# A change to a kernel

A Trainium2 kernel in raw Bass. Each change is traced through the code before it is run; then its result is given, and at the end why.

## The inputs

From the reference program:

~~~python
D_MODEL = 1024
BATCH = 1
SEQ = 1024
DEPTH = 1
N_MEM = 256
HEAD_DIM = 64
N_DIL_HEADS = 8
N_FOX_HEADS = 8
DIL_WIDTH = N_DIL_HEADS * HEAD_DIM
FOX_WIDTH = N_FOX_HEADS * HEAD_DIM
MIX_WIDTH = DIL_WIDTH + FOX_WIDTH
IN_WIDTH = 3 * DIL_WIDTH + 3 * FOX_WIDTH + N_FOX_HEADS
DIL_CONFIGS = ((128, 1), (512, 4), (2048, 16))
BLOCK = 128
N_XATTN_HEADS = 4
XATTN_HEAD_DIM = D_MODEL // N_XATTN_HEADS
D_FF = 4 * D_MODEL
EPS = 1e-6
NEG = -1e30
kernel_name = "hybrid_dilated_fox_block"
_drawn_inputs = setup_inputs
def setup_inputs(seed: int = 0) -> dict:
    key = jax.random.key(seed)
    ks = jax.random.split(key, 16)
    f32 = jnp.float32
    def w(k, shape):
        return jax.random.normal(k, shape, f32) * shape[0] ** -0.5
    def gain(k):
        return 1.0 + 0.05 * jax.random.normal(k, (D_MODEL,), f32)
    return {
        "x": jax.random.normal(ks[0], (BATCH, SEQ, D_MODEL), f32),
        "mem": jax.random.normal(ks[1], (BATCH, N_MEM, D_MODEL), f32),
        "g_mix": gain(ks[2]),
        "w_in": w(ks[3], (D_MODEL, IN_WIDTH)),
        "b_forget": 0.1 * jax.random.normal(ks[4], (N_FOX_HEADS,), f32),
        "w_out": w(ks[5], (MIX_WIDTH, D_MODEL)),
        "g_xattn": gain(ks[6]),
        "g_mem": gain(ks[7]),
        "w_xq": w(ks[8], (D_MODEL, N_XATTN_HEADS * XATTN_HEAD_DIM)),
        "w_xk": w(ks[9], (D_MODEL, N_XATTN_HEADS * XATTN_HEAD_DIM)),
        "w_xv": w(ks[10], (D_MODEL, N_XATTN_HEADS * XATTN_HEAD_DIM)),
        "w_xo": w(ks[11], (N_XATTN_HEADS * XATTN_HEAD_DIM, D_MODEL)),
        "g_mlp": gain(ks[12]),
        "w_up": w(ks[13], (D_MODEL, D_FF)),
        "w_down": w(ks[14], (D_FF, D_MODEL)),
        "g_final": gain(ks[15]),
    }
def setup_inputs(seed=0):
    import zlib
    import numpy as np
    out = dict(_drawn_inputs(seed))
    spreads = {}
    factors = {'b_forget': 2.707, 'g_xattn': 8.0, 'g_mem': 7.854, 'g_mlp': 6.335}
    for name, (base, spread) in spreads.items():
        noise = np.random.default_rng([zlib.crc32(name.encode()), seed]).standard_normal(out[name].shape)
        drawn = base * np.exp(spread * noise) if base else spread * noise
        out[name] = __import__('jax').numpy.asarray(drawn.astype(out[name].dtype))
    for name, factor in factors.items():
        out[name] = (out[name] * factor).astype(out[name].dtype)
    return out
~~~

## The kernel

This version passes the check below. Parts that the changes do not touch are left out, as marked.

~~~python
import math
from contextlib import ExitStack
import numpy as np
import concourse.bass as bass
from concourse import mybir
P = 128
T = 1024
D = 1024
KT = D // P
TT = T // P
HALF = 512
N_MEM = 256
MT = N_MEM // P
HEAD = 64
PAIRS = 8
STEPS = 16
# ... lines 17 to 22 left out
GATE_COL = 6 * PAIRS // 2 * P
KB = 1024
V_, Q_, K_, GATE_ = range(4)
PAIR_TILES = ((V_, 0), (V_, 1), (Q_, 0), (K_, 0), (Q_, 1), (K_, 1))
FIRST_TILES = ((V_, 0), (Q_, 0), (K_, 0), (GATE_, 0), (GATE_, 1), (V_, 1), (Q_, 1), (K_, 1))
PRODUCTS = 3 * KT
Q_TILES = ((0, 0), (1, 0), (0, 3), (0, 1), (1, 3), (1, 1), (0, 2), (1, 2))
N_Q_TILES = len(Q_TILES)
STEP = tuple((h, 2 * i + odd) for h, i in Q_TILES for odd in range(2))
KEY_BLOCKS = tuple(qb + 1 for _, qb in STEP)
S_BLOCKS = 15
PT_BLOCKS = 22
PT_SIZE = tuple(4 * i + 3 for _, i in Q_TILES)
def pt_start(j):
    return 0 if j % 2 == 0 else PT_BLOCKS - PT_SIZE[j]
def gaps():
    room = []
# ... lines 40 to 53 stand in the diff
            order.append(("QK", u + 1))
        order.append(("T", u))
        if u in VT_STEPS and has_next:
            order.append(("VT", VT_STEPS.index(u)))
        if u == STEPS - 1:
# ... lines 59 to 65 stand in the diff
            complete = None
        upto = round(total * sum(room[:u + 1]) / sum(room))
        while done < upto:
            j, r0 = divmod(done, PRODUCTS)
            r1 = min(PRODUCTS, r0 + upto - done)
            order.append(("G", j, r0, r1))
            if r1 == PRODUCTS:
                if complete is not None:
                    order.append(("tile", complete))
                complete = j
            done += r1 - r0
# ... lines 77 to 89 stand in the diff
X_STEPS = [("S", 0), ("S", 1), ("N", 0), ("S", 2), ("N", 1), ("Q",), ("N", 2),
           ("T", 0), ("T", 1), ("S", 3), ("S", 4), ("N", 3),
           ("T", 2), ("O", 0, 0), ("N", 4), ("S", 5),
           ("T", 3), ("O", 0, 1), ("N", 5), ("S", 6),
           ("T", 4), ("O", 1, 0), ("N", 6), ("S", 7),
# ... lines 95 to 103 stand in the diff
    f32, f32r = mybir.dt.float32, mybir.dt.float32r
    ALU, ACT, AX = mybir.AluOpType, mybir.ActivationFunctionType, mybir.AxisListType
    x_t = x[0].rearrange("(t p) d -> t p d", p=P)
    out_t = out[0].rearrange("(t p) d -> t p d", p=P)
    mem_t = mem[0].rearrange("(t p) d -> t p d", p=P)
    def k_rows(w):
        return w.rearrange("(k p) n -> p k n", p=P)
    w_in_k, w_out_k, w_xq_k, w_xk_k, w_xv_k, w_xo_k, w_up_k = map(
        k_rows, (w_in, w_out, w_xq, w_xk, w_xv, w_xo, w_up))
    bias_rows = nc.dram_tensor("bias_rows", (2 * PAIRS, 8, T), f32).ap()
    y_rows = nc.dram_tensor("y_rows", (PAIRS, P, T), f32).ap()
    inv_rows = nc.dram_tensor("inv_rows", (PAIRS, 2 * TT, P), f32).ap()
    base = 16 * KB + 448
    def at(name, shape, dt, kb):
        return nc.alloc_sbuf_tensor_at(name, shape, dt, offset=base + int(kb * KB))
    act_hi = at("act_hi", [P, KT, T], f32r, 0)
    act_lo = at("act_lo", [P, KT, T], f32r, 32)
# ... lines 121 to 128 left out
    rstd = at("rstd", [P, 2], f32, 96.9375)
    x_max = at("x_max", [P, 3, X_HEADS], f32, 97)
    x_neg = at("x_neg", [P, 3, X_HEADS], f32, 97.0625)
    x_sum = at("x_sum", [P, 3, X_HEADS], f32, 97.125)
    x_inv = at("x_inv", [P, 3, X_HEADS], f32, 97.1875)
    b_col = at("b_col", [8, 1], f32, 97.25)
    row_sum = [at(f"row_sum{i}", [P, P], f32, kb) for i, kb in enumerate((97.375, 93.5))]
    slot_kb = [98, 106, 114, 134, 142, 150, 158, 166]
    w_hi = [at(f"w_hi{i}", [P, 1024], f32r, kb) for i, kb in enumerate(slot_kb)]
    w_lo = [at(f"w_lo{i}", [P, 1024], f32r, kb + 4) for i, kb in enumerate(slot_kb)]
    raw = [at(f"raw{i}", [P, 1024], f32, 122 + 4 * i) for i in range(2)]
    sets = [[134 + 32 * a + 16 * h for h in range(2)] for a in range(2)]
    qhl = [[at(f"qhl{a}{h}", [P, T], f32r, sets[a][h]) for h in range(2)] for a in range(2)]
    khh = [[at(f"khh{a}{h}", [P, T], f32r, sets[a][h] + 4) for h in range(2)] for a in range(2)]
    qb_ = [[at(f"qb{a}{h}", [HEAD + 4, T], f32r, sets[a][h] + 8) for h in range(2)] for a in range(2)]
    klb = [[at(f"klb{a}{h}", [HEAD + 4, T], f32r, sets[a][h] + 12) for h in range(2)] for a in range(2)]
    V = [at(f"V{a}", [P, TT, 2, P], f32r, kb) for a, kb in enumerate((198, 114))]
# ... lines 146 to 158 stand in the diff
    gate_hi = at("gate_hi", [P, 1024], f32r, 182)
    gate_lo = at("gate_lo", [P, 1024], f32r, 186)
    gate_z = at("gate_z", [8, T], f32, 190)
    gate_e = at("gate_e", [8, T], f32, 194)
    cum = at("cum", [8, T], f32, 174)
    cum_hi = at("cum_hi", [8, T], f32r, 166)
    cum_lo = at("cum_lo", [8, T], f32r, 170)
    a_hn = [at(f"a_hn{i}", [P, D], f32, 166 + 4 * i) for i in range(2)]
    a_gain = at("a_gain", [P, D], f32, 174)
    c_hn = [at(f"c_hn{i}", [P, D], f32, 174 + 4 * i) for i in range(2)]
    c_gain = at("c_gain", [P, D], f32, 182)
    x_hn = [at(f"x_hn{i}", [P, D], f32, kb) for i, kb in enumerate((186, 202))]
    x_gain = at("x_gain", [P, D], f32, 198)
    m_gain = at("m_gain", [P, D], f32, 186)
    m_in = at("m_in", [P, D], f32, 130)
    mT_hi = at("mT_hi", [P, KT, N_MEM], f32r, 190)
    mT_lo = at("mT_lo", [P, KT, N_MEM], f32r, 198)
# ... lines 176 to 186 left out
    with ExitStack() as ctx:
        def sem(name):
            return ctx.enter_context(nc.semaphore(name))
        psS = [ctx.enter_context(nc.psum_tensor(f"psS{i}", [P, 1024], f32)) for i in range(2)]
        psG = [ctx.enter_context(nc.psum_tensor(f"psG{i}", [P, HALF], f32)) for i in range(2)]
        psO = ctx.enter_context(nc.psum_tensor("psO", [P, 2, HALF], f32))
        psX = [psS[0][:], psS[1][:], psO[:].rearrange("p a n -> p (a n)")]
# ... lines 194 to 206 left out
        gate_lo_done = sem("gate_lo_done")
        gate_act = sem("gate_act")
        gate_dve = sem("gate_dve")
        cum_stored = sem("cum_stored")
        bias_loaded = [sem(f"bias_loaded{i}") for i in range(2)]
        mask_loaded = sem("mask_loaded")
        hi_done = sem("hi_done")
        lo_done = sem("lo_done")
        tile_done = sem("tile_done")
        tile_out = sem("tile_out")
        qk_done = sem("qk_done")
        vt_done = sem("vt_done")
        vt_hi = sem("vt_hi")
        vt_out = sem("vt_out")
        qk_hi = sem("qk_hi")
        raw_gate = sem("raw_gate")
        max_gate = sem("max_gate")
# ... lines 224 to 229 stand in the diff
        o_low_out = sem("o_low_out")
# ... lines 231 to 241 stand in the diff
        n_sq = sem("n_sq")
        n_var = sem("n_var")
        n_std = sem("n_std")
        n_chain = sem("n_chain")
        n_hn = sem("n_hn")
        n_tr = sem("n_tr")
        n_hi = sem("n_hi")
        n_lo = sem("n_lo")
        sx_done = sem("sx_done")
        sx_max = sem("sx_max")
        sx_neg = sem("sx_neg")
        sx_exp = sem("sx_exp")
        sx_inv = sem("sx_inv")
        sx_norm = sem("sx_norm")
        sx_tr = sem("sx_tr")
        sx_pT = sem("sx_pT")
        hi_out = sem("hi_out")
# ... lines 259 to 263 left out
        def pt_places(part, u):
            first, n, even = pt_start(u // 2), KEY_BLOCKS[u], 1 - u % 2
            return part[:, first + even:first + even + 2 * n - 1:2, :]
        def S_of(u):
            n = KEY_BLOCKS[u % STEPS]
# ... lines 269 to 273 left out
        B_BLOCKS = 3 * PAIRS
# ... lines 275 to 298 left out
        def sums_region():
            return psS[0][0:2 * TT, HALF:HALF + P]
        def v_region(region):
            return psS[region][:, HALF:2 * HALF].rearrange("p (b h d) -> p b h d", h=2, d=HEAD)
        def out_bank(t):
            if t in (2, 3, 4, 5):
                return psS[(t - 2) // 2][:, (t % 2) * HALF:(t % 2 + 1) * HALF]
# ... lines 306 to 311 left out
        def _(sp):
            def gain(i, dst, g):
                sp.dma_start(dst[:], g.rearrange("(a d) -> a d", a=1).to_broadcast([P, D])).then_inc(gain_loaded[i], 16)
            def raw_pair(p, j, col=None):
                src = w_in_k[:, :, bass.ds(col, P)] if col is not None else pair_cols(w_in_k, p, j)
                if not isinstance(p, int) or 3 * p + j:
                    sp.wait_ge(lo_done, p * 3 + j)
                    sp.sem_inc(raw_gate, 1)
# ... lines 320 to 348 left out
            for r, src in ((4, cum_hi[:].bitcast(f32)), (5, cum_lo[:].bitcast(f32)), (2, gate_z[:]), (3, gate_e[:])):
                sp.dma_start(bias_rows[PAIRS:2 * PAIRS, r, :], src).then_inc(cum_stored, 16)
# ... lines 351 to 365 left out
                        sp.wait_ge(max_done, p * 16 + 16)
                        sp.dma_start(mask[:], masks_c[bass.ds(turn, 1), :, :].rearrange("o p n -> (o p) n")).then_inc(mask_loaded, 16)
            with sp.Fori(0, 3) as it:
                for par in range(2):
                    pair_loads(it, it * 2 + par, par)
            pair_loads(3, 6, 0)
            def two_rows(w, half, i):
                return w[:, 2 * i:2 * i + 2, half * HALF:(half + 1) * HALF]
            def rows(r):
                return r[:].rearrange("p (k n) -> p k n", n=HALF)
            def cols(r):
                return r[:].rearrange("p (k n) -> p k n", n=P)
            def out_block(m):
                if m == 4:
                    sp.wait_ge(pv_done, PAIRS * N_Q_TILES)
                else:
                    before = max([n for n in range(m) if raw_of(n)[0] == raw_of(m)[0]], default=-1)
# ... lines 383 to 396 stand in the diff
            out_block(0)
            for k in range(PAIRS - 1):
                y_load(k)
                if k in (1, 3, 6):
                    out_block({1: 1, 3: 2, 6: 3}[k])
            out_block(5)
            out_block(4)
            y_load(PAIRS - 1)
            for t in range(TT):
                if t == 0:
                    sp.wait_ge(pv_done, PAIRS * N_Q_TILES)
                sp.dma_start(X[:, t, :], x_t[t]).then_inc(x_loaded[t], 16)
            gain(2, m_gain, g_mem)
            sp.dma_start(m_in[:], mem_t[0]).then_inc(m_loaded[0], 16)
            out_block(6)
            out_block(7)
            gain(1, c_gain, g_xattn)
# ... lines 414 to 419 left out
            for m in range(8):
                raw_block(C_XO + m, m % 2, two_rows(w_xo_k, m // 4, m % 4), rows)
                if m == 5:
                    sp.wait_ge(tile_done, G_XO)
                    gain(3, x_gain, g_mlp)
            with sp.Fori(0, GROUPS) as g:
                for i in range(8):
                    if i < 4:
                        raw_block(g * 8 + (C_MLP + i), i % 2, w_up_k[:, :, bass.ds(g * HALF + i * P, P)], cols)
                    else:
                        raw_block(g * 8 + (C_MLP + i), i % 2, w_down[bass.ds(g * HALF + (i - 4) * P, P), :], lambda r: r[:])
            sp.wait_ge(tile_done, G_MLP + (GROUPS - 1) * MLP_TILES + 8)
            gain(4, f_gain, g_final)
            for t in range(TT):
                sp.wait_ge(n_hn, N_F + t + 1)
                sp.dma_start(out_t[t], f_hn[t % 2][:]).then_inc(out_stored[t % 2], 16)
            for i in range(2):
# ... lines 437 to 444 stand in the diff
                    if kind == "PV":
# ... lines 446 to 465 stand in the diff
            pair_pool(6, 0, True)
            pair_pool(7, 1, False)
            y_scale(PAIRS - 1)
        @block.tensor
        def _(pe):
            def split_products(dst, parts, last_inc=None):
                n = len(parts)
                for k, (sh, sl, mh, ml) in enumerate(parts):
                    nc.tensor.matmul(dst, sh, mh, start=(k == 0), stop=False)
                    nc.tensor.matmul(dst, sh, ml, start=False, stop=False)
                    mm = nc.tensor.matmul(dst, sl, mh, start=False, stop=(k == n - 1))
                return mm
            def col_block(slot_hi, slot_lo, k):
                return slot_hi[:, k * P:(k + 1) * P], slot_lo[:, k * P:(k + 1) * P]
            def proj(j, chunk, half, r0, r1, slots):
                for r in range(r0, r1):
                    k, part = divmod(r, 3)
                    hi, lo = col_block(*slots[chunk], k)
                    mh = act_hi[:, k, half * HALF:(half + 1) * HALF]
                    ml = act_lo[:, k, half * HALF:(half + 1) * HALF]
# ... lines 486 to 489 left out
            def scores(par, h, qb, u):
                n = (qb + 1) * P
                rows_q = slice(qb * P, (qb + 1) * P)
                for c in range(0, n, HALF):
                    dst = psS[u % 2][:, c:min(n, c + HALF)]
# ... lines 495 to 498 left out
            def v_transposes(i, region):
                for b in range(4):
                    c = (4 * i + b) * P
                    mm = nc.tensor.transpose(psS[region][:, HALF + b * P:HALF + (b + 1) * P], vT[:, c:c + P], ident[:])
                mm.then_inc(vt_done, 1)
            def norm_tr(n, src):
# ... lines 505 to 507 left out
                for k in range(KT):
                    mm = nc.tensor.transpose(psS[n % 2][:, k * P:(k + 1) * P], src[:, k * P:(k + 1) * P], ident[:])
# ... lines 510 to 534 left out
            def out_product(t, r):
                k, part = divmod(r, 3)
                tok, cs = slice(t * P, (t + 1) * P), slice((k % 2) * HALF, (k % 2 + 1) * HALF)
                hi, lo = w_hi[OUT_SLOTS[k // 2]][:, cs], w_lo[OUT_SLOTS[k // 2]][:, cs]
                a, b = ((act_hi, hi), (act_hi, lo), (act_lo, hi))[part]
                return nc.tensor.matmul(out_bank(t), a[:, k, tok], b, start=(r == 0), stop=(r == PRODUCTS - 1))
            def early_products(t, r0, r1):
                for r in range(r0, r1):
                    if t == 0 and r % 3 == 0:
                        pe.wait_ge(y_lo, r // 3 + 1)
                    if t == 0 and r % 6 == 0:
                        pe.wait_ge(lo_done, B_BLOCKS + C_OUT + r // 6 + 1)
                    if r == 0:
                        pe.wait_ge(tile_out, body_tile(PAIRS - 1, -1))
                    out_product(t, r)
            def pair_pe(p, par, has_next):
                for ev in pair_steps(has_next):
                    kind, u = ev[0], ev[1]
                    h, qb = STEP[u % STEPS]
                    if kind == "T":
                        pe.wait_ge(exp_done, p * 16 + (u + 1))
                        for b in range(qb + 1):
                            mm = nc.tensor.transpose(psS[u % 2][:, b * P:(b + 1) * P], S_of(u)[:, b * P:(b + 1) * P], ident[:])
# ... lines 558 to 564 stand in the diff
                            scores(1 - par, 0, 0, u)
                        else:
                            if u == 4:
                                pe.wait_ge(tile_out, body_tile(p, -1))
                            elif u == VT_STEPS[0] + 2 and has_next:
                                pe.wait_ge(vt_out, p * 2 + 3)
                            elif u == VT_STEPS[1] + 2 and has_next:
# ... lines 572 to 578 stand in the diff
                    elif kind == "VT":
                        pe.wait_ge(tile_out, body_tile(p, u))
                        v_transposes(u, 0)
                    elif kind == "G":
                        j, r0, r1 = ev[1:]
                        chunk, half = PAIR_TILES[j]
                        if r0 == 0:
                            pe.wait_ge(tile_out, body_tile(p, j - 2))
                            if half == 0:
                                pe.wait_ge(lo_done, p * 3 + (3 + chunk + 1))
                        slot = pair_slot(par, chunk)
                        proj(j, 0, half, r0, r1, [(w_hi[slot], w_lo[slot])])
                    elif kind == "PV":
                        (h, i), first = Q_TILES[u], pt_start(u)
                        if u == 0:
                            pe.wait_ge(vt_out, p * 2 + 2)
                        pe.wait_ge(pT_lo_done, p * 16 + (2 * u + 2))
                        if u >= 2:
                            pe.wait_ge(o_out, p * N_Q_TILES + (u - 1))
                        for b in range(2 * i + 2):
                            n = 1 if b == 2 * i + 1 else 2
                            places = slice(first + 2 * b, first + 2 * b + n)
                            for part in (pT_hi, pT_lo):
                                mm = nc.tensor.matmul(psO[:, u % 2, 0:n * P], V[par][:, b, h, :],
                                                      part[:, places, :].rearrange("p b n -> p (b n)"),
                                                      start=(b == 0 and part is pT_hi), stop=(n == 1 and part is pT_lo))
# ... lines 605 to 614 left out
            def token_tile(psum, t, slots4):
                parts = []
                for k in range(KT):
# ... lines 618 to 620 left out
                    parts.append((act_hi[:, k, tok], act_lo[:, k, tok], w_hi[i][:, cs], w_lo[i][:, cs]))
# ... lines 622 to 633 left out
            pe.wait_ge(inv_done, PAIRS)
            for t in (2, 3, 4, 5):
                early_products(t, 0, Y_PRODUCTS)
            pe.wait_ge(y_lo, PAIRS)
            for t in range(TT):
                if t >= 6:
                    pe.wait_ge(tile_out, G_OUT + t - 5)
                for r in range(Y_PRODUCTS if t < 6 else 0, PRODUCTS):
# ... lines 642 to 680 left out
            def q_tile(i, half, bank):
                tok = slice(half * HALF, (half + 1) * HALF)
                split_products(psG[bank][:], [(*col_block(w_hi[X_SLOTS[i]], w_lo[X_SLOTS[i]], k), act_hi[:, k, tok], act_lo[:, k, tok])
# ... lines 684 to 706 left out
            def x_transposes(t):
                pe.wait_ge(sx_norm, t + 1)
                for b in range(2 * X_HEADS):
                    h, c = divmod(b, 2)
# ... lines 711 to 723 left out
            for ev in X_STEPS:
                if ev[0] == "S":
                    x_scores(ev[1])
                elif ev[0] == "T":
                    x_transposes(ev[1])
                elif ev[0] == "O":
                    x_outputs(*ev[1:])
                elif ev[0] == "Q":
# ... lines 732 to 734 left out
            def mlp_group(g):
                for j in range(8):
                    half, c = divmod(j, 4)
# ... lines 738 to 744 left out
                    split_products(psG[j % 2][:], [(*col_block(w_hi[MLP_SLOTS[c]], w_lo[MLP_SLOTS[c]], k), act_hi[:, k, tok], act_lo[:, k, tok])
# ... lines 746 to 762 left out
        def _(act):
            def split_hi(dst, src, sem_, *waits):
                for s_, v in waits:
                    act.wait_ge(s_, v)
                nc.scalar.activation(dst, src, ACT.Copy).then_inc(sem_, 1)
# ... lines 768 to 777 left out
            def norm_hi(n, dst):
                act.wait_ge(n_tr, n + 1)
                nc.scalar.activation(dst, psS[n % 2][:].rearrange("p (k t) -> p k t", t=P), ACT.Copy).then_inc(n_hi, 1)
            def act_tile(t):
                return act_hi[:, :, t * P:(t + 1) * P]
# ... lines 783 to 794 left out
            def qk_hi_out(j, chunk, half, a):
                tok = slice(half * HALF, (half + 1) * HALF)
                for h in range(2):
# ... lines 798 to 800 left out
                    for dst in places:
                        e = nc.scalar.activation(dst, src, ACT.Copy, scale=1.0 / math.sqrt(HEAD) if chunk == Q_ else 1.0)
# ... lines 803 to 816 left out
            def exp_step(u, value, par):
                act.wait_ge(max_done, value)
                h, qb = STEP[u % STEPS]
                at_ = h * TT + qb
                nc.scalar.activation(S_of(u), S_of(u), ACT.Exp, bias=row_max[:, u % 2:u % 2 + 1], scale=-1.0,
                                     accum_out=row_sum[par][:, at_:at_ + 1]).then_inc(exp_done, 1)
            def v_hi(i, a, region, value):
                act.wait_ge(vt_done, value)
                nc.scalar.activation(V[a][:, 4 * i:4 * i + 4, :, 0:HEAD], v_region(region), ACT.Copy).then_inc(vt_hi, 1)
            for i in range(2):
                v_hi(i, 0, i, i + 1)
            exp_step(0, 1, 0)
            act.wait_ge(cum_stored, 64)
            def block_hi(m, slot, value=None, i=None):
                if m is not None:
                    i, n = raw_of(m)
                    value = 16 * n
                act.wait_ge(rawC[i], value)
# ... lines 835 to 849 stand in the diff
                            m = OUT_STEPS.index(u)
                            block_hi(C_OUT + m, OUT_SLOTS[m])
                    elif kind == "Y":
                        y_hi_out(u)
                    elif kind == "VT":
                        v_hi(u, 1 - par, 0, p * 2 + (u + 3))
                    elif kind == "PV":
                        act.wait_ge(pv_done, p * N_Q_TILES + (u + 1))
                        nc.scalar.activation(o_low[:], psO[HEAD:P, u % 2, 0:2 * P], ACT.Copy).then_inc(o_low_out, 1)
                    elif kind == "last":
                        act.wait_ge(tile_done, body_tile(p, -1))
                        qk_hi_out(LAST, *PAIR_TILES[LAST], par)
                    elif kind == "tile" and PAIR_TILES[u][0] != V_ and u != LAST:
                        act.wait_ge(tile_done, body_tile(p, u))
                        qk_hi_out(u, *PAIR_TILES[u], 1 - par)
                    ahead = SPLIT_AT.get((kind, u))
                    if ahead and has_next and (splits or ahead < 3):
                        act.wait_ge(tile_done, body_tile(p, {1: -1, 2: 1, 3: 4}[ahead]))
                        split_hi(w_hi[pair_slot(par, ahead)][:], raw[0][:], hi_done, (rawB, p * 48 + 16 * (ahead + 2)))
            with act.Fori(0, 3) as it:
                for par in range(2):
                    pair_act(it * 2 + par, par, True, True)
            pair_act(6, 0, True, False)
            pair_act(7, 1, False, False)
            y_hi_out(PAIRS - 1)
            for m in range(4, 8):
                if m < 6:
                    act.wait_ge(y_lo, PAIRS - 5 + m)
# ... lines 878 to 926 left out
            def x_pT(t):
# ... lines 928 to 932 left out
                nc.scalar.activation(pTx[q % 2][:, :, o:o + P], psX[t % 3].rearrange("p (b t) -> p b t", t=P), ACT.Copy).then_inc(sx_pT, 1)
            def x_out(q, part):
                for h in (2 * part, 2 * part + 1):
                    g = G_PV + X_HEADS * q + h
                    act.wait_ge(tile_done, g + 1)
                    nc.scalar.activation(act_hi[:, 2 * h:2 * h + 2, q * 256:(q + 1) * 256],
                                         psG[g % 2][:].rearrange("p (j t) -> p j t", j=2), ACT.Copy).then_inc(hi_out, 1)
            for ev in X_STEPS:
                if ev[0] == "S":
                    x_exp(ev[1])
                elif ev[0] == "T":
                    x_pT(ev[1])
                elif ev[0] == "O":
                    x_out(*ev[1:])
                elif ev[0] == "Q":
# ... lines 948 to 960 left out
            def mlp_group(g, first, last):
                for j in range(8):
                    half, c = divmod(j, 4)
# ... lines 964 to 967 left out
                    nc.scalar.activation(a_hi[:, c, half * HALF:(half + 1) * HALF], r_ff[:, j % 2, :], ACT.Copy).then_inc(hi_out, 1)
# ... lines 969 to 988 left out
        def _(dve):
            def lo_part(dst, src, hi, sem_):
                nc.vector.tensor_tensor(dst, src, hi.bitcast(f32), ALU.subtract).then_inc(sem_, 1)
            def norm_var(n):
                i = slice(n % 2, n % 2 + 1)
                dve.wait_ge(n_sq, n + 1)
                nc.vector.tensor_scalar(var[:, i], sum_sq[:, i], 1.0 / D, EPS, ALU.mult, ALU.add).then_inc(n_var, 1)
            def norm_scale(n, src, dst, gain_t, *waits):
# ... lines 997 to 1000 left out
                nc.vector.scalar_tensor_tensor(newt[:, 0, i], rstd0[:, i], rstd0[:, i], var[:, i], ALU.mult, ALU.mult).then_inc(n_chain, 1)
                dve.wait_ge(n_chain, 4 * n + 2)
                nc.vector.tensor_scalar(newt[:, 1, i], newt[:, 0, i], -0.5, 1.5, ALU.mult, ALU.add).then_inc(n_chain, 1)
                dve.wait_ge(n_chain, 4 * n + 3)
                nc.vector.tensor_tensor(rstd[:, i], rstd0[:, i], newt[:, 1, i], ALU.mult).then_inc(n_chain, 1)
# ... lines 1006 to 1008 left out
                nc.vector.scalar_tensor_tensor(dst[:], src, rstd[:, i], gain_t[:], ALU.mult, ALU.mult).then_inc(n_hn, 1)
            def norm_lo(n, dst_lo, dst_hi):
                dve.wait_ge(n_hi, n + 1)
                lo_part(dst_lo, psS[n % 2][:].rearrange("p (k t) -> p k t", t=P), dst_hi, n_lo)
            def act_tile(a, t):
                return a[:, :, t * P:(t + 1) * P]
            def block_lo(n, slot, src, places=None):
                dve.wait_ge(hi_done, n + 1)
                hi, lo = places or (w_hi[slot], w_lo[slot])
                lo_part(lo[:], src[:], hi[:], lo_done)
            def later_lo(m, slot):
                block_lo(B_BLOCKS + m, slot, raw[raw_of(m)[0]])
            def tile_rest(j, chunk, half, a, hi_count):
# ... lines 1022 to 1024 left out
                else:
                    dve.wait_ge(qk_hi, hi_count)
                    for h in range(2):
                        src = psG[j % 2][h * HEAD:(h + 1) * HEAD, :]
                        if chunk == Q_:
                            e = nc.vector.scalar_tensor_tensor(qhl[a][h][HEAD:P, tok], src, 1.0 / math.sqrt(HEAD),
                                                               qhl[a][h][0:HEAD, tok].bitcast(f32), ALU.mult, ALU.subtract)
                        else:
                            e = nc.vector.tensor_tensor(klb[a][h][0:HEAD, tok], src, khh[a][h][0:HEAD, tok].bitcast(f32),
                                                        ALU.subtract)
                    e.then_inc(tile_out, 1)
            nc.vector.memset(gate_raw[:], 0.0).then_inc(gate_zeroed, 1)
            for t in range(TT + 2):
# ... lines 1038 to 1045 left out
                if t >= 2:
                    norm_lo(t - 2, act_tile(act_lo, t - 2), act_tile(act_hi, t - 2))
# ... lines 1048 to 1054 left out
            lo_part(gate_lo[:], gate_raw[:], gate_hi[:], gate_lo_done)
            def v_lo(i, a, region, value):
                dve.wait_ge(vt_hi, value)
                bs = slice(4 * i, 4 * i + 4)
                lo_part(V[a][:, bs, :, HEAD:P], v_region(region), V[a][:, bs, :, 0:HEAD], vt_out)
# ... lines 1060 to 1062 left out
            for j, (chunk, half) in enumerate(FIRST_TILES):
# ... lines 1064 to 1075 left out
                if j == 5:
                    dve.wait_ge(gate_act, 1)
                    nc.vector.tensor_scalar(gate_z[:], gate_z[:], -1.0, 0.0, ALU.mult, ALU.max).then_inc(gate_dve, 1)
# ... lines 1079 to 1084 left out
                    nc.vector.tensor_copy(cum_hi[:], cum[:]).then_inc(gate_dve, 1)
                    dve.wait_ge(gate_dve, 4)
                    nc.vector.tensor_tensor(cum_lo[:], cum[:], cum_hi[:].bitcast(f32), ALU.subtract).then_inc(gate_dve, 1)
                    dve.wait_ge(gate_dve, 5)
                    nc.vector.tensor_scalar(gate_z[:], cum_hi[:].bitcast(f32), -1.0, None, ALU.mult).then_inc(gate_dve, 1)
                    nc.vector.tensor_scalar(gate_e[:], cum_lo[:].bitcast(f32), -1.0, None, ALU.mult).then_inc(gate_dve, 1)
            def max_step(u, value):
                n = KEY_BLOCKS[u % STEPS] * P
                dve.wait_ge(qk_done, value)
                dve.sem_inc(max_gate, 1)
                nc.vector.tensor_tensor_reduce(out=S_of(u), in0=psS[u % 2][:, 0:n], in1=mask[:, T - n:T], scale=-1.0,
                                               scalar=3.0e38, op0=ALU.add, op1=ALU.min,
                                               accum_out=row_max[:, u % 2:u % 2 + 1]).then_inc(max_done, 1)
            for i in range(2):
                v_lo(i, 0, i, i + 1)
            dve.wait_ge(mask_loaded, 16)
            max_step(0, 1)
# ... lines 1102 to 1108 stand in the diff
                    h, qb = STEP[u % STEPS]
                    if kind == "QK":
                        if u == STEPS and splits and par == 1:
                            dve.wait_ge(mask_loaded, it * 16 + 32)
# ... lines 1113 to 1119 stand in the diff
                                                        o_low[:, at_], ALU.add)
# ... lines 1121 to 1127 stand in the diff
                        dve.wait_ge(tile_done, body_tile(p, u))
                        if u != LAST:
                            tile_rest(u, chunk, half, 1 - par, p * 4 + (4 + QK_COUNT.get(u, 0)))
                    elif kind == "Y":
                        y_split(u)
                    elif kind == "last":
                        dve.wait_ge(tile_done, body_tile(p, -1))
                        tile_rest(LAST, *PAIR_TILES[LAST], par, p * 4 + 4)
                    elif kind == "VT":
# ... lines 1137 to 1145 stand in the diff
                    ahead = SPLIT_AT.get((kind, u))
                    if ahead and has_next and (splits or ahead < 3):
                        block_lo(p * 3 + (3 + ahead), pair_slot(par, ahead), raw[0])
            with dve.Fori(0, 3) as it:
                for par in range(2):
                    pair_dve(it, it * 2 + par, par, True, True)
            pair_dve(3, 6, 0, True, False)
            pair_dve(3, 7, 1, False, False)
            def add_residual(g, t, half):
                dve.wait_ge(tile_done, g + 1)
                cs = slice(half * HALF, (half + 1) * HALF)
                src = out_bank(t) if g < G_OUT + TT else psG[g % 2][:]
                nc.vector.tensor_tensor(X[:, t, cs], X[:, t, cs], src, ALU.add).then_inc(tile_out, 1)
            y_split(PAIRS - 1)
            for t in range(1, TT):
                dve.wait_ge(x_loaded[t - 1], 32)
                add_residual(G_OUT + t - 1, t - 1, 0)
# ... lines 1163 to 1173 left out
            def residual_norm_dve(g0, n0, hn, gain_t, gain_sem, extra, tiles=TT):
                for t in range(TT):
# ... lines 1176 to 1179 left out
                    if t >= 2:
                        norm_lo(n - 2, act_tile(act_lo, t - 2), act_tile(act_hi, t - 2))
# ... lines 1182 to 1184 left out
            def last_norm_los(n0):
                for t in (TT - 2, TT - 1):
                    norm_lo(n0 + t, act_tile(act_lo, t), act_tile(act_hi, t))
# ... lines 1188 to 1219 left out
            def q_out(n, chunk, half, bank):
                dve.wait_ge(tile_done, n + (G_XQ + 1))
                nc.vector.tensor_scalar(qx[:, bass.ds(chunk, 1), half * HALF:(half + 1) * HALF].rearrange("p o n -> p (o n)"),
                                        psG[bank][:], 1.0 / math.sqrt(D // X_HEADS), None, ALU.mult).then_inc(tile_out, 1)
# ... lines 1224 to 1231 left out
            def x_row_max(t):
# ... lines 1233 to 1236 left out
                nc.vector.tensor_scalar(x_neg[:, t % 3, :], x_max[:, t % 3, :], -1.0, None, ALU.mult).then_inc(sx_neg, 1)
            def x_normalise(t):
# ... lines 1239 to 1241 left out
                nc.vector.tensor_tensor(Sx[t % 3][:], Sx[t % 3][:],
                                        x_inv[:, t % 3, :].rearrange("p (h o) -> p h o", o=1).to_broadcast([P, X_HEADS, N_MEM]),
                                        ALU.mult).then_inc(sx_norm, 1)
            def x_out_lo(q, part):
                for h in (2 * part, 2 * part + 1):
# ... lines 1247 to 1249 left out
                    lo_part(act_lo[:, 2 * h:2 * h + 2, tok], psG[g % 2][:].rearrange("p (j t) -> p j t", j=2),
                            act_hi[:, 2 * h:2 * h + 2, tok], tile_out)
            for ev in X_STEPS:
                if ev[0] == "S":
                    x_row_max(ev[1])
                elif ev[0] == "N":
                    x_normalise(ev[1])
                elif ev[0] == "O":
                    x_out_lo(*ev[1:])
                elif ev[0] == "Q":
# ... lines 1260 to 1272 left out
            def mlp_group(g, first, last):
                for j in range(8):
                    half, c = divmod(j, 4)
                    cs = slice(half * HALF, (half + 1) * HALF)
                    dve.wait_ge(relu_out, g * 8 + (j + 1))
                    nc.vector.tensor_tensor(r_ff[:, j % 2, :], r_ff[:, j % 2, :], r_ff[:, j % 2, :], ALU.mult).then_inc(sq_out, 1)
                    dve.wait_ge(hi_out, g * 8 + (2 * KT + j + 1))
                    lo_part(a_lo[:, c, cs], r_ff[:, j % 2, :], a_hi[:, c, cs], tile_out)
# ... lines 1281 to 1313 left out
def _shape_constants():
# ... lines 1315 to 1320 left out
    bias = np.zeros((2 * PAIRS, 8, T), np.float32)
    bias[:, (0, 1, 6, 7), :] = 1.0
    alibi = (slopes[:, None] * np.arange(T)[None, :]).astype(np.float32)
    bias[:PAIRS, 2], bias[:PAIRS, 4] = -alibi, alibi
    return {"ident": ident, "masks": np.stack([dilated, dilated, causal, causal]), "bias": bias}
def kernel(**inputs):
# ... lines 1327 to 1330 left out
    for name in _INS:
        a = np.ascontiguousarray(inputs[name])
        arrays[f"in_{name}_dram"] = a
        args.append(nc.dram_tensor(f"in_{name}_dram", a.shape, mybir.dt.from_np(a.dtype), kind="ExternalInput").ap())
    for name, a in _shape_constants().items():
        arrays[f"const_{name}_dram"] = a
        args.append(nc.dram_tensor(f"const_{name}_dram", a.shape, mybir.dt.from_np(a.dtype), kind="ExternalInput").ap())
    args.append(nc.dram_tensor("out_0_dram", (1, T, D), mybir.dt.float32, kind="ExternalOutput").ap())
# ... lines 1339 to 1341 left out
~~~

## The check

Each version is built for the chip and then run in the instruction-level simulator with its race detector on. The run must end, and the outputs must be finite and agree with the reference within bounds. A version can fail by a data race, a semaphore race, a deadlock, NaN or inf, wrong values, a read of memory that it has not written, or a refusal by the build. The simulator fills memory that was never written with NaN and refuses most reads of bytes that still belong to an earlier tile.

## Change 1, to the kernel above

~~~diff
--- before.py
+++ after.py
@@ -40,14 +40,15 @@
     for u in range(STEPS):
         n, n1 = KEY_BLOCKS[u], KEY_BLOCKS[(u + 1) % STEPS]
         scores = 0.24 * (1 + (n1 > 4)) + 0.11 * n1
-        outputs = 0.12 * 2 * PT_SIZE[u // 2 - 1] / 2 if u % 2 == 0 and u else 0.0
+        outputs = 0.12 * 2 * PT_SIZE[u // 2 - 1] / 2 if u % 2 and u > 2 else 0.0
         room.append(max(0.3, 1.1 + 0.3 * n - outputs) + max(0.0, 0.3 + 0.11 * n1 - scores))
+    room[-1] += 2.0
     return room
 def pair_steps(has_next):
     room = gaps()
     total = PRODUCTS * len(PAIR_TILES) if has_next else 0
     order = []
-    done = early = 0
+    done = 0
     complete = None
     for u in range(STEPS):
         if u + 1 < STEPS or has_next:
@@ -59,7 +60,7 @@
             order.append(("RT", 0))
         if u == 0:
             order.append(("last", len(PAIR_TILES) - 1))
-        if u and u % 2 == 0:
+        if u > 2 and u % 2:
             order.append(("PV", u // 2 - 1))
         if complete is not None:
             order.append(("tile", complete))
@@ -77,13 +78,10 @@
         if not has_next:
             if u in Y_STEPS:
                 order.append(("Y", Y_STEPS.index(u)))
-            if u > Y_STEPS[-1]:
-                upto = round(EARLY_PRODUCTS * (u - Y_STEPS[-1]) / (STEPS - 1 - Y_STEPS[-1]))
-                while early < upto:
-                    t, r0 = divmod(early, Y_PRODUCTS)
-                    r1 = min(Y_PRODUCTS, r0 + upto - early)
-                    order.append(("P", t, r0, r1))
-                    early += r1 - r0
+            if u - 1 in Y_STEPS:
+                k = Y_STEPS.index(u - 1)
+                for t in range(2):
+                    order.append(("P", t, 3 * k, 3 * k + 3))
         if u == STEPS - 1:
             order.append(("PV", N_Q_TILES - 1))
     return order
@@ -95,9 +93,8 @@
            ("T", 5), ("O", 1, 1), ("N", 7),
            ("T", 6), ("O", 2, 0), ("T", 7), ("O", 2, 1), ("O", 3, 0), ("O", 3, 1)]
 Q_LAST = ((0, 0), (1, 0), (0, 1), (1, 1))
-Y_STEPS = (2, 3, 4, 5, 6, 7, 8)
+Y_STEPS = (4, 6, 8, 9, 11, 13, 14)
 Y_PRODUCTS = 3 * (PAIRS - 1)
-EARLY_PRODUCTS = 2 * Y_PRODUCTS
 VT_STEPS = (6, 10)
 def hybrid_layer(nc, x, mem, g_mix, w_in, b_forget, w_out, g_xattn, g_mem, w_xq, w_xk, w_xv, w_xo,
                  g_mlp, w_up, w_down, g_final, ident_c, masks_c, bias_c, out):
@@ -146,13 +143,14 @@
     vT = at("vT", [P, T], f32, 126)
     pT_hi = at("pT_hi", [P, PT_BLOCKS, P], f32r, 64)
     pT_lo = at("pT_lo", [P, PT_BLOCKS, P], f32r, 75)
+    pT_all = at("pT_all", [P, PT_BLOCKS, P], f32, 75)
     S = at("S", [P, S_BLOCKS * P], f32, 86)
     y_out = [at(f"y_out{i}", [HEAD, 2 * P], f32, 94 + i) for i in range(2)]
     o_low = at("o_low", [HEAD, 2 * P], f32, 206)
     inv_T = at("inv_T", [P, P], f32, 207)
     mask = at("mask", [P, T], f32, 130)
-    y_raw = [at(f"y_raw{i}", [P, T], f32, 98 + 8 * i) for i in range(2)]
-    y_inv = [at(f"y_inv{i}", [P, T], f32, 102 + 8 * i) for i in range(2)]
+    y_raw = [at(f"y_raw{k}", [P, T], f32, 32 + 4 * k) for k in range(PAIRS)]
+    y_inv = [at(f"y_inv{i}", [P, T], f32, 98 + 4 * i) for i in range(4)]
     first_k = (at("first_k_hi", [P, 1024], f32r, 114), at("first_k_lo", [P, 1024], f32r, 118))
     raw_first = [at(f"raw_first{i}", [P, 1024], f32, 198 + 4 * i) for i in range(2)]
     gate_raw = at("gate_raw", [P, 1024], f32, 178)
@@ -224,6 +222,7 @@
         max_done = sem("max_done")
         exp_done = sem("exp_done")
         tr_done = sem("tr_done")
+        pT_all_done = sem("pT_all_done")
         pT_hi_done = sem("pT_hi_done")
         pT_lo_done = sem("pT_lo_done")
         pv_done = sem("pv_done")
@@ -231,11 +230,9 @@
         o_out = sem("o_out")
         sums_turned = sem("sums_turned")
         inv_done = sem("inv_done")
-        inv_free = sem("inv_free")
         inv_stored = sem("inv_stored")
-        y_free = sem("y_free")
-        y_stored = sem("y_stored")
-        y_loaded = [sem(f"y_loaded{i}") for i in range(2)]
+        y_stored = [sem(f"y_stored{i}") for i in range(2)]
+        y_loaded = [sem(f"y_loaded{i}") for i in range(4)]
         y_scaled = sem("y_scaled")
         y_hi = sem("y_hi")
         y_lo = sem("y_lo")
@@ -383,14 +380,15 @@
                     sp.wait_ge(lo_done, B_BLOCKS + before + 1)
                 sp.dma_start(rows(raw[raw_of(m)[0]]), two_rows(w_out_k, m // 4, m % 4)).then_inc(rawC[raw_of(m)[0]], 16)
             def y_load(k):
-                i = k % 2
-                sp.wait_ge(y_stored, 16 * N_Q_TILES * (k + 1))
-                sp.wait_ge(inv_stored, 16 * (k + 1))
+                i = k % 4
+                for odd in range(2):
+                    sp.wait_ge(y_stored[odd], 8 * N_Q_TILES * (k + 1) + 16)
+                sp.wait_ge(inv_stored, 16 * (k + 1) + 16)
                 if k == 0:
                     sp.wait_ge(tile_done, body_tile(PAIRS - 1, -1))
-                if k >= 2:
-                    sp.wait_ge(y_lo, k - 1)
-                sp.dma_start(y_raw[i][:], y_rows[k]).then_inc(y_loaded[i], 16)
+                if k >= 4:
+                    sp.wait_ge(y_scaled, k - 3)
+                sp.dma_start(y_raw[k][:], y_rows[k]).then_inc(y_loaded[i], 16)
                 for h in range(2):
                     inv = inv_rows[k, h * TT:(h + 1) * TT, :].rearrange("(a q) n -> a (q n)", a=1)
                     sp.dma_start(y_inv[i][h * HEAD:(h + 1) * HEAD, :], inv.to_broadcast([HEAD, T])).then_inc(y_loaded[i], 16)
@@ -437,8 +435,9 @@
                 sp.wait_ge(out_stored[i], 16 * TT // 2)
         @block.gpsimd
         def _(pool):
-            pool.sem_inc(y_free, 2)
-            pool.sem_inc(inv_free, 1)
+            for odd in range(2):
+                pool.sem_inc(y_stored[odd], 16)
+            pool.sem_inc(inv_stored, 16)
             def pair_pool(p, par, has_next):
                 for ev in pair_steps(has_next):
                     kind, u = ev[0], ev[1]
@@ -446,20 +445,21 @@
                         h, i = Q_TILES[u]
                         rows = y_rows[bass.ds(p, 1), h * HEAD:(h + 1) * HEAD, i * 2 * P:(i + 1) * 2 * P]
                         pool.wait_ge(o_out, p * N_Q_TILES + (u + 1))
-                        pool.dma_start(rows.rearrange("o d n -> (o d) n"), y_out[u % 2][:]).then_inc(y_stored, 16)
-                        pool.wait_ge(y_stored, p * (16 * N_Q_TILES) + 16 * (u + 1))
-                        pool.sem_inc(y_free, 1)
+                        pool.dma_start(rows.rearrange("o d n -> (o d) n"), y_out[u % 2][:]).then_inc(y_stored[u % 2], 16)
+                    elif kind == "T":
+                        pool.wait_ge(pT_all_done, p * 16 + (u + 1))
+                        pool.wait_ge(pT_hi_done, p * 16 + (u + 1))
+                        nc.gpsimd.tensor_tensor(pt_places(pT_lo, u), pt_places(pT_all, u), pt_places(pT_hi, u).bitcast(f32),
+                                                ALU.subtract).then_inc(pT_lo_done, 1)
                     elif kind == "RT":
                         rows = inv_rows[bass.ds(p, 1), :, :]
                         pool.wait_ge(inv_done, p + 1)
                         pool.dma_start(rows.rearrange("o q n -> (o q) n"), inv_T[par * 32:par * 32 + 2 * TT, :]).then_inc(inv_stored, 16)
-                        pool.wait_ge(inv_stored, p * 16 + 16)
-                        pool.sem_inc(inv_free, 1)
                     elif kind == "Y":
                         y_scale(u)
             def y_scale(k):
-                pool.wait_ge(y_loaded[k % 2], 48 * (k // 2 + 1))
-                nc.gpsimd.tensor_tensor(y_raw[k % 2][:], y_raw[k % 2][:], y_inv[k % 2][:], ALU.mult).then_inc(y_scaled, 1)
+                pool.wait_ge(y_loaded[k % 4], 48 * (k // 4 + 1))
+                nc.gpsimd.tensor_tensor(y_raw[k][:], y_raw[k][:], y_inv[k % 4][:], ALU.mult).then_inc(y_scaled, 1)
             with pool.Fori(0, 3) as it:
                 for par in range(2):
                     pair_pool(it * 2 + par, par, True)
@@ -558,7 +558,8 @@
                         mm.then_inc(tr_done, 1)
                     elif kind == "QK":
                         if u >= 2:
-                            pe.wait_ge(pT_lo_done, p * 16 + (u - 1))
+                            pe.wait_ge(pT_all_done, p * 16 + (u - 1))
+                            pe.wait_ge(pT_hi_done, p * 16 + (u - 1))
                         if u == STEPS:
                             pe.wait_ge(tile_out, body_tile(p, 3))
                             pe.wait_ge(bias_loaded[1 - par], bias_count(p, par))
@@ -572,7 +573,8 @@
                                 pe.wait_ge(vt_out, p * 2 + 4)
                             scores(par, h, qb, u)
                     elif kind == "RT":
-                        pe.wait_ge(pT_lo_done, p * 16 + 15)
+                        pe.wait_ge(pT_all_done, p * 16 + 15)
+                        pe.wait_ge(pT_hi_done, p * 16 + 15)
                         nc.tensor.transpose(psS[0][:, HALF:HALF + P], row_sum[par][:], ident[:]).then_inc(sums_turned, 1)
                     elif kind == "P":
                         early_products(*ev[1:])
@@ -835,15 +837,15 @@
                 nc.scalar.activation(w_hi[slot][:], raw[i][:], ACT.Copy).then_inc(hi_done, 1)
             def y_hi_out(k):
                 act.wait_ge(y_scaled, k + 1)
-                nc.scalar.activation(act_hi[:, k, :], y_raw[k % 2][:], ACT.Copy).then_inc(y_hi, 1)
+                nc.scalar.activation(act_hi[:, k, :], y_raw[k][:], ACT.Copy).then_inc(y_hi, 1)
             def pair_act(p, par, has_next, splits):
                 for ev in pair_steps(has_next):
                     kind, u = ev[0], ev[1]
                     if kind == "T":
                         n = KEY_BLOCKS[u]
                         act.wait_ge(tr_done, p * 16 + (u + 1))
-                        nc.scalar.activation(pt_places(pT_hi, u), psS[u % 2][:, 0:n * P].rearrange("p (b n) -> p b n", n=P),
-                                             ACT.Copy).then_inc(pT_hi_done, 1)
+                        nc.scalar.activation(pt_places(pT_all, u), psS[u % 2][:, 0:n * P].rearrange("p (b n) -> p b n", n=P),
+                                             ACT.Copy).then_inc(pT_all_done, 1)
                         if u + 1 < STEPS or has_next:
                             exp_step(u + 1, p * 16 + (u + 2), par if u + 1 < STEPS else 1 - par)
                         if not has_next and u in OUT_STEPS:
@@ -1102,7 +1104,7 @@
             dve.wait_ge(cum_stored, 64)
             def y_split(k):
                 dve.wait_ge(y_hi, k + 1)
-                lo_part(act_lo[:, k, :], y_raw[k % 2][:], act_hi[:, k, :], y_lo)
+                lo_part(act_lo[:, k, :], y_raw[k][:], act_hi[:, k, :], y_lo)
             def pair_dve(it, p, par, has_next, splits):
                 for ev in pair_steps(has_next):
                     kind, u = ev[0], ev[1]
@@ -1113,7 +1115,7 @@
                         max_step(u, p * 16 + (u + 1))
                     elif kind == "PV":
                         dve.wait_ge(o_low_out, p * N_Q_TILES + (u + 1))
-                        dve.wait_ge(y_free, p * N_Q_TILES + (u + 1))
+                        dve.wait_ge(y_stored[u % 2], p * (8 * N_Q_TILES) + 16 * (u // 2 + 1))
                         for odd in range(2):
                             at_ = slice((1 - odd) * P, (2 - odd) * P)
                             e = nc.vector.tensor_tensor(y_out[u % 2][:, odd * P:(odd + 1) * P], psO[0:HEAD, u % 2, at_],
@@ -1121,7 +1123,7 @@
                         e.then_inc(o_out, 1)
                     elif kind == "RT":
                         dve.wait_ge(sums_turned, p + 1)
-                        dve.wait_ge(inv_free, p + 1)
+                        dve.wait_ge(inv_stored, p * 16 + 16)
                         nc.vector.reciprocal(inv_T[par * 32:par * 32 + 2 * TT, :], sums_region()).then_inc(inv_done, 1)
                     elif kind == "tile":
                         chunk, half = PAIR_TILES[u]
@@ -1137,9 +1139,9 @@
                         v_lo(u, 1 - par, 0, p * 2 + (u + 3))
                     elif kind == "T":
                         n = KEY_BLOCKS[u]
-                        dve.wait_ge(pT_hi_done, p * 16 + (u + 1))
-                        lo_part(pt_places(pT_lo, u), psS[u % 2][:, 0:n * P].rearrange("p (b n) -> p b n", n=P),
-                                pt_places(pT_hi, u), pT_lo_done)
+                        dve.wait_ge(tr_done, p * 16 + (u + 1))
+                        nc.vector.tensor_copy(pt_places(pT_hi, u), psS[u % 2][:, 0:n * P].rearrange("p (b n) -> p b n", n=P)
+                                              ).then_inc(pT_hi_done, 1)
                         if not has_next and u in OUT_STEPS:
                             m = OUT_STEPS.index(u)
                             later_lo(C_OUT + m, OUT_SLOTS[m])
~~~

### Trace

**Step 1. The diff in order.**
- `gaps()`: the output cost moves to odd steps from 3, and `room[-1] += 2.0`. `early` goes.
- `pair_steps`: PV(u//2-1) moves from even u to odd u > 2, so PV(6) now sits in step 15, where PV(7) already was.
- P events: 3 products for each of t = 0, 1 in the step after each Y. `Y_STEPS` becomes (4,6,8,9,11,13,14).
- Buffers: `pT_all` at 75 (on `pT_lo`), `y_raw[k]` at 32+4k (on `act_lo`), `y_inv` four at 98..110.
- Semaphores: `pT_all_done` is new. `inv_free` and `y_free` go. `y_stored` splits by parity, and `y_loaded` becomes four.
- SP `y_load`: new counts and a `y_scaled` wait.
- Pool: pre-increments, stores without self-waits, and the new T subtraction.
- PE: QK and RT wait for `pT_all_done` and `pT_hi_done`.
- ACT: T writes `pT_all`. DVE: T writes `pT_hi` after `tr_done`, and PV and RT wait on the store semaphores.

**Step 2. Event order.** KEY_BLOCKS is 1,2,1,2,7,8,3,4,7,8,3,4,5,6,5,6. The new room sums to 34.36 and `total` is 144. `done` after steps 3, 5, 8, 10, 14, 15 is 25, 52, 76, 96, 129, 144. Tile 0 ends in step 3 (event in step 4, before VT at 6). Tile 1 ends in step 5 (event 6, before VT at 10). Tile 3 ends in step 10 (event 11), ahead of QK(16)'s wait on `body_tile(p, 3)` in step 15. Tile 4 ends in step 14 and tile 5 in step 15. No G start waits for a later tile event. `SPLIT_AT` and `OUT_STEPS` are not printed, so whether their keys still suit the moved PV, Y and P events cannot be settled.

**Step 3. Are pT places overwritten before PV reads them?** Tiles j and j+2 share a start. PV(0) is in step 3, and tile 2 begins with T(4). ACT and DVE both wait `tr_done` of T(4). Matmuls complete in program order (the Trainium skill, "TensorE: Matmul & The Clock Gate"), so PV(0) has finished. The middle case, PV(3) in step 9 before T(10), is the same. PV(6) and PV(7) precede the next pair's T(0). Pool's reads are covered because PV waits `pT_lo_done`. Neighbouring sizes sum to at most 22, and the even and odd places are disjoint.

**Step 4. The in-place subtraction.** `pT_all` is 22·128·4 = 11264 bytes, 75 to 86, ending where `S` starts. Pool reads and writes the same element, all in SBUF, legal for GpSimd. Both of its sources have their waits.

**Step 5. PSUM reads in T.** ACT: `act.wait_ge(tr_done, p * 16 + (u + 1))`, then it reads `psS[u % 2][:, 0:n * P]`. DVE: `dve.wait_ge(tr_done, p * 16 + (u + 1))`, then it reads the same range. Does anything order the two? The old DVE waited `pT_hi_done`, set by ACT; that wait is gone. At p=0, u=0 both may start when `tr_done` is 1, on bank 0 of `psS[0]`, all four quadrants. ACT's T(0) does not wait for DVE's copy, nor the reverse. "PSUM — Partial Sum Buffer" in the Trainium skill counts ScalarE-read with VectorE-read of one bank and quadrant as a collision. This is a bank conflict, if the detector counts two reads.

**Step 6. Store semaphores.** `y_stored[odd]` starts at 16 and gains 64 per pair. DVE's PV waits p·64+16(u//2+1): 16 for the first, 80 at p=1, u=0. Each means that all earlier stores of that parity landed. SP waits 64(k+1)+16, which is all stores through pair k. `inv_stored` is 16 at RT of p=0 and 16(k+1)+16 for the load. At most one store per semaphore is in flight. The DMA page's rule that a DMA semaphore be 0 at first DMA use is not met by the pre-increments; the printed lines do not show whether the build checks it.

**Step 7. y buffers.** `y_raw[k]` lies on `act_lo[:, k, :]`. The first load waits `tile_done` for `body_tile(7,-1)`, after the last projection, and later loads follow on SP. `y_split` is an in-place subtraction after `y_hi`. `y_inv[i]` reuse at k=4 waits `y_scaled` ≥ 1, and at k=7 ≥ 4. `y_loaded[k % 4]` reaches 48, then 96, the second load issued only after the first was consumed. The P events name r = 3k..3k+3, and t=0 takes the `y_lo` wait before t=1.

**Step 8. The removed distance around PV(6) and PV(7).** There is a single `o_low`. ACT writes it after `pv_done`: `nc.scalar.activation(o_low[:], psO[HEAD:P, u % 2, 0:2 * P], ...)`. DVE reads `o_low[:, at_]` after `o_low_out`. What stops ACT's write for PV(u+1) before DVE has read for PV(u)?
- Middle: PV(2) is in step 7, PV(3) in step 9. In T(8) ACT's `exp_step(9)` waits a `max_done` that DVE signals in step 8, after its PV(2). That closes it.
- End, pair 7: step 15 holds T(15), RT, PV(6), P, PV(7). ACT goes from PV(6) directly to PV(7) and waits only `pv_done` ≥ 64.

**Step 9. Can `pv_done` = 64 imply that DVE finished PV(6)?** PE's PV(7) waits `o_out` ≥ 56+6 = 62, covering PV(0) to PV(5) only. It waits `pT_lo_done` ≥ 128, from Pool's T(15), which needs DVE's T(15); that precedes PV(6) in DVE order. Before the change the DVE itself produced `pT_lo` for T(15) after its PV(6) in step 14, and that was the closing edge. P waits `y_lo` ≥ 7, signalled in step 14. RT's semaphores precede PV(6). No printed edge leads from DVE's PV(6) read to ACT's PV(7) write. Moreover DVE's PV(6) can be held by `y_stored[0]` while ACT and PE proceed.

**Step 10. Pairs 0 to 6.** Between PV(6) and PV(7) lie tile 4 and the rest of G5. ACT's tile 4 waits `tile_done`, a PE signal, and DVE follows ACT through `qk_hi`. The remaining G5 pieces have r0 > 0, so they have no wait. The same write-after-read gap is open in pair 0.

**Step 11. Weighing.** Two unordered pairs stand: the simultaneous ACT and DVE reads of one `psS` bank from T(0), and ACT's overwrite of `o_low` for PV(7) against DVE's read for PV(6). The second is an ordinary SBUF race and needs no PSUM rule. Unprinted tables could give a deadlock, but nothing printed shows one. The forecast is a data race.

Verdict before the run: it fails with a data race (chance of passing: 6 in 100).

### Result

The version failed with a data race.

~~~text
PsumBankConflict: PSUM bank conflict (core 0): DVE READ(psS0) and the earlier Activation READ(psS0) both use PSUM bank 0, partitions 0-31, and nothing orders them: the earlier instruction is Activation instruction #48 and engine DVE is only synchronized with Activation instructions through #47.
Prior Instruction I-5813 : ACT Activation wait:S[tr_done]>=R[Activation_tmp_5810] out=[dt.float32@pT_all_106_set+128:[[2816, 128], [1, 128]]] in=[dt.float32@psS0_set:[[1024, 128], [1, 128]], 0, 1, 0] func=ActivationFunctionType.Copy  update:S[pT_all_done]++1
Current Instruction I-7220 : DVE TensorCopy wait:S[tr_done]>=R[DVE_tmp_7217] out=[dt.float32r@pT_hi_104_set+128:[[2816, 128], [1, 128]]] in=[dt.float32@psS0_set:[[1024, 128], [1, 128]]]  update:S[pT_hi_done]++1
~~~

## Trying a fix

Step 5 found it: #48 (I-5813) is ACT's `pT_all` copy and I-7220 is DVE's `pT_hi` copy; DVE is synchronized with Activation only through #47. DVE must wait for `pT_all_done`, keeping both copies. The `o_low` race of steps 8 to 10 needs ACT to wait for `o_out`.

~~~diff
--- before.py
+++ after.py
@@ -858,4 +858,5 @@
                     elif kind == "PV":
                         act.wait_ge(pv_done, p * N_Q_TILES + (u + 1))
+                        act.wait_ge(o_out, p * N_Q_TILES + u)
                         nc.scalar.activation(o_low[:], psO[HEAD:P, u % 2, 0:2 * P], ACT.Copy).then_inc(o_low_out, 1)
                     elif kind == "last":
@@ -1140,5 +1141,5 @@
                     elif kind == "T":
                         n = KEY_BLOCKS[u]
-                        dve.wait_ge(tr_done, p * 16 + (u + 1))
+                        dve.wait_ge(pT_all_done, p * 16 + (u + 1))
                         nc.vector.tensor_copy(pt_places(pT_hi, u), psS[u % 2][:, 0:n * P].rearrange("p (b n) -> p b n", n=P)
                                               ).then_inc(pT_hi_done, 1)
~~~

ACT signals `pT_all_done` after its read and had waited for `tr_done`, so DVE's copy follows both. The value `p * N_Q_TILES + u` counts every earlier DVE output, so `o_low` is rewritten only after its last read. Neither wait names a later event in its peer's order, and no count changes. The unprinted `SPLIT_AT` and `OUT_STEPS` could still hide a deadlock or a second race, which keeps the forecast below certainty. Chance of passing: 80 in 100.

The patched version stopped with an error in the simulator.

~~~text
RuntimeError: Attempt to update semaphore #157 y_stored0 in software dma but it must start at 0 and instead its value is 16
~~~

### A second try, on top of the first

The bank conflict no longer shows; a second fault that it hid does. Semaphore #157, `y_stored0`, must be 0 at its first software DMA but holds 16: `pool.sem_inc(y_stored[odd], 16)` puts it there before the first PV store. Change 1 added that line, and step 6 left open whether it was checked. `y_stored[1]` and `inv_stored` carry the same slip. All three must start at 0, with 16 taken off each wait. DVE's PV then needs `p * (8 * N_Q_TILES) + 16 * (u // 2)`, the earlier stores of that parity: 0 for PV(0) and PV(1) of pair 0, 64 at p=1, u=0. RT needs `p * 16`. SP needs 64(k+1) per parity and 16(k+1). The stores stay free of Pool's own waits.

~~~diff
--- before.py
+++ after.py
@@ -383,6 +383,6 @@
                 i = k % 4
                 for odd in range(2):
-                    sp.wait_ge(y_stored[odd], 8 * N_Q_TILES * (k + 1) + 16)
-                sp.wait_ge(inv_stored, 16 * (k + 1) + 16)
+                    sp.wait_ge(y_stored[odd], 8 * N_Q_TILES * (k + 1))
+                sp.wait_ge(inv_stored, 16 * (k + 1))
                 if k == 0:
                     sp.wait_ge(tile_done, body_tile(PAIRS - 1, -1))
@@ -436,7 +436,4 @@
         @block.gpsimd
         def _(pool):
-            for odd in range(2):
-                pool.sem_inc(y_stored[odd], 16)
-            pool.sem_inc(inv_stored, 16)
             def pair_pool(p, par, has_next):
                 for ev in pair_steps(has_next):
@@ -1117,5 +1114,5 @@
                     elif kind == "PV":
                         dve.wait_ge(o_low_out, p * N_Q_TILES + (u + 1))
-                        dve.wait_ge(y_stored[u % 2], p * (8 * N_Q_TILES) + 16 * (u // 2 + 1))
+                        dve.wait_ge(y_stored[u % 2], p * (8 * N_Q_TILES) + 16 * (u // 2))
                         for odd in range(2):
                             at_ = slice((1 - odd) * P, (2 - odd) * P)
@@ -1125,5 +1122,5 @@
                     elif kind == "RT":
                         dve.wait_ge(sums_turned, p + 1)
-                        dve.wait_ge(inv_stored, p * 16 + 16)
+                        dve.wait_ge(inv_stored, p * 16)
                         nc.vector.reciprocal(inv_T[par * 32:par * 32 + 2 * TT, :], sums_region()).then_inc(inv_done, 1)
                     elif kind == "tile":
~~~

Every value drops by the 16 that the removed increments supplied, so each wait counts the same landed stores. The first waits are for 0 and pass at once; the next store is issued only after DVE's output, so its increment is ordered after the wait. The remaining risk is a later fault in pair 7, such as a table in the left-out lines that does not suit the moved Y and P events; it weighs less than the closed counts. Chance of passing: 84 in 100.

The patched version passed the check.

The run confirms the counts from zero and shows no deadlock; the patched version was not run on a chip. It cures both reported faults. The `o_out` wait ran in both tries, but no run tested it alone. ACT and DVE no longer read one `psS` bank at once. DVE, behind the same wait, could instead copy from `pT_all` in SBUF, which would leave ACT's read as the only one of `psS` in T.

## Why change 1 failed

The first rule comes from the message and from the PSUM page of the Trainium skill: two engines may not use one bank and quadrant unordered, two reads included. Before the change, `dve.wait_ge(pT_hi_done, ...)`, which ACT incremented, ordered these lines.

The second comes from the simulator's refusal and from the DMA page of the Trainium skill: a software DMA's semaphore must be 0 at its first DMA use. Before the change, the initial credits sat on `y_free` and `inv_free`, which no DMA increments.

A chip would be harmed by the first fault too where the two reads overlap: the PSUM page measured ScalarE-read with VectorE-read on one bank and quadrant as raising `PSUM_COLLISION`, mostly with wrong data read.

The trace in hindsight. The forecast was right, and step 5 decided it with the reported pair. Step 3 is false in "Tiles j and j+2 share a start": even tiles start at 0, but odd ones at 19, 15, 15 and 11; they share the end, 22. Its conclusion holds.

The `o_low` gap of steps 8 to 10 is real in the printed lines. The patched version closes it with `act.wait_ge(o_out, p * N_Q_TILES + u)`; no run reported that race.

The first result settles step 5's doubt about two reads, and the first try settles step 6's about pre-incremented DMA semaphores: the build let them through and the simulator refused them. The pass settles step 2's about the unprinted `SPLIT_AT` and `OUT_STEPS`, since the event order is unchanged.

To carry over. When a copy chain between two engines is rearranged so that both start from the producer's semaphore, check whether both now access one PSUM bank and quadrant unordered, reads included. When an event moves next to its successor, check what still orders the reuse of a single buffer such as `o_low`. When a credit semaphore is merged into a software DMA's own semaphore, start it at 0 and take the credit off the waits.
